# A change to a kernel

A Trainium2 kernel in raw Bass. Each change is traced through the code before it is run; then its result is given, and at the end why.

## The inputs

From the reference program:

~~~python
D_MODEL = 1024
BATCH = 1
SEQ = 512
DEPTH = 1
MIX_WIDTH = D_MODEL
CONV_WIDTH = D_MODEL // 2
CONV_GROUPS = 8
CONV_GROUP_DIM = CONV_WIDTH // CONV_GROUPS
CONV_KSIZE = 31
GMLP_WIDTH = MIX_WIDTH - CONV_WIDTH
GMLP_HEADS = 8
GMLP_HEAD_DIM = GMLP_WIDTH // GMLP_HEADS
CHUNK = 128
N_GROUPS = 4
EXPERTS_PER_GROUP = 8
N_EXPERTS = N_GROUPS * EXPERTS_PER_GROUP
TOP_K_INNER = 2
D_EXPERT = D_MODEL // 4
N_MOD = 6
EPS = 1e-6
kernel_name = "hybrid_conv_gmlp_hmoe_block"
_drawn_inputs = setup_inputs
def setup_inputs(seed: int = 0) -> dict:
    key = jax.random.key(seed)
    ks = jax.random.split(key, 24)
    f32 = jnp.float32
    L, D = DEPTH, D_MODEL
    n = lambda k, shape, s: jax.random.normal(k, shape, f32) * s
    return {
        "x": n(ks[0], (BATCH, SEQ, D), 1.0),
        "c": n(ks[1], (BATCH, D), 1.0),
        "w_ada": n(ks[2], (L, D, N_MOD * D), 0.5 * D ** -0.5),
        "b_ada": n(ks[3], (L, N_MOD * D), 0.01),
        "g_mix": 1.0 + n(ks[4], (L, D), 0.02),
        "w_in": n(ks[5], (L, D, 2 * MIX_WIDTH), D ** -0.5),
        "conv_w": n(ks[6], (L, CONV_KSIZE, CONV_WIDTH), CONV_KSIZE ** -0.5),
        "conv_b": n(ks[7], (L, CONV_WIDTH), 0.01),
        "conv_ln_g": 1.0 + n(ks[8], (L, CONV_GROUPS, CONV_GROUP_DIM), 0.02),
        "conv_ln_b": n(ks[9], (L, CONV_GROUPS, CONV_GROUP_DIM), 0.01),
        "sgu_ln_g": 1.0 + n(ks[10], (L, GMLP_HEADS, GMLP_HEAD_DIM), 0.02),
        "sgu_ln_b": n(ks[11], (L, GMLP_HEADS, GMLP_HEAD_DIM), 0.01),
        "sgu_w": n(ks[12], (L, GMLP_HEADS, CHUNK, CHUNK), CHUNK ** -0.5),
        "sgu_b": 1.0 + n(ks[13], (L, GMLP_HEADS, CHUNK), 0.1),
        "w_out": n(ks[14], (L, MIX_WIDTH, D), MIX_WIDTH ** -0.5),
        "g_ffn": 1.0 + n(ks[15], (L, D), 0.02),
        "w_coarse": n(ks[16], (L, D, N_GROUPS), D ** -0.5),
        "b_coarse": n(ks[17], (L, N_GROUPS), 0.01),
        "w_fine": n(ks[18], (L, N_GROUPS, D, EXPERTS_PER_GROUP), D ** -0.5),
        "b_fine": n(ks[19], (L, N_GROUPS, EXPERTS_PER_GROUP), 0.01),
        "w_gate": n(ks[20], (L, N_EXPERTS, D, D_EXPERT), D ** -0.5),
        "w_up": n(ks[21], (L, N_EXPERTS, D, D_EXPERT), D ** -0.5),
        "w_down": n(ks[22], (L, N_EXPERTS, D_EXPERT, D), D_EXPERT ** -0.5),
        "g_final": 1.0 + n(ks[23], (D,), 0.02),
    }
def setup_inputs(seed=0):
    import zlib
    import numpy as np
    out = dict(_drawn_inputs(seed))
    spreads = {}
    factors = {'b_ada': 4.465,
     'g_mix': 7.957,
     'conv_b': 8.0,
     'conv_ln_g': 8.0,
     'conv_ln_b': 64.0,
     'sgu_ln_g': 8.0,
     'sgu_ln_b': 8.0,
     'sgu_b': 3.194,
     'g_ffn': 5.961,
     'b_coarse': 8.0,
     'b_fine': 8.0,
     'g_final': 8.541}
    for name, (base, spread) in spreads.items():
        noise = np.random.default_rng([zlib.crc32(name.encode()), seed]).standard_normal(out[name].shape)
        drawn = base * np.exp(spread * noise) if base else spread * noise
        out[name] = __import__('jax').numpy.asarray(drawn.astype(out[name].dtype))
    for name, factor in factors.items():
        out[name] = (out[name] * factor).astype(out[name].dtype)
    return out
~~~

## The kernel

This version passes the check below. Parts that the changes do not touch are left out, as marked.

~~~python
from contextlib import ExitStack, contextmanager
import concourse.bass as bass
from concourse import mybir
P = 128
F32 = mybir.dt.float32
F16 = mybir.dt.float16
I32 = mybir.dt.int32
U32 = mybir.dt.uint32
ALU = mybir.AluOpType
ACT = mybir.ActivationFunctionType
AX_X = mybir.AxisListType.X
def build_block(nc, x, c, w_ada, b_ada, g_mix, w_in, conv_w, conv_b, conv_ln_g, conv_ln_b,
                sgu_ln_g, sgu_ln_b, sgu_w, sgu_b, w_out, g_ffn, w_coarse, b_coarse,
                w_fine, b_fine, w_gate, w_up, w_down, g_final, out):
    S, D = x.shape[1], x.shape[2]
    KC = D // P
    T = S // P
    CW = conv_w.shape[2]
    CT = CW // P
    TAPS = conv_w.shape[1]
    PAD = TAPS - 1
    HEADS = sgu_w.shape[1]
    HD = CW // HEADS
    G = w_coarse.shape[2]
    EG = w_fine.shape[3]
    NE = G * EG
# ... lines 27 to 29 left out
    HALF = D // 2
    SLOTS = 64
    NR = G + NE
    EPS = 1e-6
    RING = 6
    N_CONST = 6
    SLOT_W = 2 * KC * DE + FC * D
    GU_W = 2 * KC * DE
# ... lines 38 to 46 stand in the diff
    with ExitStack() as ctx:
        def sb(name, shape, dt=F32):
            return ctx.enter_context(nc.sbuf_tensor(name, shape, dt))
        def sem(name):
            return ctx.enter_context(nc.semaphore(name))
        ps = ctx.enter_context(nc.psum_tensor("ps", [P, 8, HALF], F32))
        ring = sb("ring", [P, RING * SLOT_W])
        work = sb("work", [P, 12288])
        x_sb = sb("x_sb", [P, T, D])
        mod2 = sb("mod2", [P, HALF])
        ident = sb("ident", [P, P])
        ones = sb("ones", [P, P])
        group_mean = sb("group_mean", [P, P])
        slot_iota = sb("slot_iota", [P, P])
        before16 = sb("before16", [P, P], F16)
        ones16 = sb("ones16", [P, P], F16)
        w_router = sb("w_router", [P, KC, NR])
        conv_c = sb("conv_c", [P, CT, NV])
        b_router = sb("b_router", [P, NR])
        c_col = sb("c_col", [P, KC])
        logits = sb("logits", [P, T, NR])
        gffn_col = sb("gffn_col", [P, KC])
        mod1_nat = sb("mod1_nat", [P, 2, KC])
        mod_col = sb("mod_col", [P, 2, KC])
# ... lines 71 to 77 stand in the diff
            return ring[:, off:off + n]
        def ada_buf(b):
            return ring_at(b * ROUND, ROUND)
        o = ADA_BUFS * ROUND
        bada_sb = ring_at(o, ROUNDS * HALF).rearrange("p (r n) -> p r n", r=ROUNDS)
        c_rep = ring_at(o + ROUNDS * HALF, KC * 32).rearrange("p (k m) -> p k m", k=KC)
        o = 2 * SLOT_W
        win_u = ring_at(o, KC * CW).rearrange("p (k n) -> p k n", k=KC)
        win_v = ring_at(o + 4096, KC * CW).rearrange("p (k n) -> p k n", k=KC)
        h_t = ring_at(o + 8192, KC * S).rearrange("p (k n) -> p k n", k=KC)
# ... lines 88 to 98 left out
        xn2 = ring_at(o + 8192, 2 * D).rearrange("p (b k n) -> p b k n", b=2, k=KC)
        gt1b = ring_at(o + 11264, D)
        wout_sb = work[:, 0:8192].rearrange("p (m n) -> p m n", m=KC)
        y_cat = work[:, 8192:12288].rearrange("p (m n) -> p m n", m=KC)
        xn = work[:, 0:4096].rearrange("p (t n) -> p t n", t=T)
        sig = work[:, 4096:5120].rearrange("p (b n) -> p b n", b=2)
        w_sgu_raw = work[:, 5120:6144].rearrange("p (h n) -> p h n", h=HEADS)
        conv_raw = work[0:NV, 6144:6656]
        fine_raw = work[:, 6656:6912].rearrange("p (g k e) -> p g k e", g=G, k=KC)
        coarse_raw = work[:, 6912:6944].rearrange("p (k g) -> p k g", k=KC)
# ... lines 109 to 121 stand in the diff
            return a if dt == F32 else a.bitcast(dt)
        coarse8 = rt(T * 8).rearrange("p (t n) -> p t n", t=T)
        top_c = rt(T * 8).rearrange("p (t n) -> p t n", t=T)
        top_ci = rt(T * 8, U32).rearrange("p (t n) -> p t n", t=T)
        c_exp = rt(T * 8).rearrange("p (t n) -> p t n", t=T)
        neg_max = rt(T)
        p_grp = rt(T)
        grp = rt(T)
        grp_hot = rt(T * G).rearrange("p (t g) -> p t g", t=T)
        fine_m = rt(T * NE).rearrange("p (t g e) -> p t g e", t=T, g=G)
        fine_s = rt(T * EG).rearrange("p (t e) -> p t e", t=T)
        top_f = rt(T * 8).rearrange("p (t n) -> p t n", t=T)
        top_fi = rt(T * 8, U32).rearrange("p (t n) -> p t n", t=T)
        gate_k = rt(2 * T).rearrange("p (k t) -> p k t", k=2)
        expert_k = rt(2 * T).rearrange("p (k t) -> p k t", k=2)
        e_diff = rt(T)
        hot0 = rt(T * NE).rearrange("p (t e) -> p t e", t=T)
        hot1 = rt(T * NE).rearrange("p (t e) -> p t e", t=T)
# ... lines 140 to 160 stand in the diff
        consts_in = sem("consts_in")
        norm_ready = sem("norm_ready")
        bada_in = sem("bada_in")
# ... lines 164 to 167 left out
        expert_in = [sem(f"expert_in{r}") for r in range(RING)]
# ... lines 169 to 226 left out
        c_exp_ready = sem("c_exp_ready")
        diff_ready = sem("diff_ready")
        diff_exp = sem("diff_exp")
# ... lines 230 to 232 left out
        places_ready = sem("places_ready")
        routed = sem("routed")
        picks_ready = sem("picks_ready")
        rows_found = sem("rows_found")
        rows_ready = sem("rows_ready")
        gathered = [sem(f"gathered{b}") for b in range(XG)]
        xg_turned = sem("xg_turned")
# ... lines 240 to 245 left out
        down_done = sem("down_done")
        y_ready = sem("y_ready")
        scattered = [sem(f"scattered{b}") for b in range(2)]
# ... lines 249 to 261 left out
        ov_down = sem("ov_down")
        ov_y = sem("ov_y")
# ... lines 264 to 266 left out
        tokens_here = sem("tokens_here")
        all_scattered = sem("all_scattered")
        gfin_in = sem("gfin_in")
# ... lines 270 to 279 stand in the diff
        out_rows = out.rearrange("b (t p) d -> (b t) p d", p=P)
        ada_v = w_ada.rearrange("l (p k) n -> (l p) k n", k=KC)
        win_dram = w_in.rearrange("l (k p) n -> (l p) k n", k=KC)
# ... lines 283 to 288 left out
        def load_expert(eng, e, slot, done):
# ... lines 290 to 303 left out
        def _(sp):
            for t in range(T):
                sp.dma_start(x_sb[:, t, :], x_rows[t]).then_inc(x_in[t], 16)
            def ada_unit(n):
                b = n % ADA_BUFS
                if n >= ADA_BUFS:
                    sp.wait_ge(ada_used, n - ADA_BUFS + 1)
                r, k = n // KC, n % KC
                sp.dma_start(ada_buf(b), ada_v[:, k, r * ROUND:(r + 1) * ROUND]).then_inc(ada_in[b], 16)
            for n in range(KC):
                ada_unit(n)
            for q, dst, first in ((0, win_a, 0), (1, win_g, CW), (3, win_v, 3 * CW), (2, win_u, 2 * CW)):
                sp.dma_start(dst, win_dram[:, :, first:first + CW]).then_inc(win_in[q], 16)
            for n in range(KC, ROUNDS * KC):
                ada_unit(n)
            sp.wait_ge(z_done, 2 * CT)
            for h in range(HEADS):
                rows = slice(HD * (h % 2), HD * (h % 2) + HD)
                sp.dma_start(sgu_b_row[rows, h // 2, :], sgu_b[0, h:h + 1, :].to_broadcast([HD, P])
                             ).then_inc(sgu_rows_in, 16)
            sp.wait_ge(glu_ready, CT)
            sp.wait_ge(sgu_w_ready, 2)
            sp.wait_ge(router_packed, 1)
            sp.wait_ge(gt1_spread, 2)
            sp.wait_ge(mod_cols_in[0], 32)
            sp.dma_start(wout_sb, wout_dram).then_inc(wout_in, 16)
            sp.wait_ge(ada_used, ROUNDS * KC)
            sp.wait_ge(mod_rows_ready, ROUNDS)
            load_expert(sp, 0, 0, expert_in[0])
            load_expert(sp, 1, 1, expert_in[1])
            sp.wait_ge(z_done, 2 * CT + CT + T)
            load_expert(sp, 2, 2, expert_in[2])
            load_expert(sp, 3, 3, expert_in[3])
            sp.wait_ge(conv_out, CT)
            sp.wait_ge(sgu_out, CT)
            load_expert(sp, 4, 4, expert_in[4])
            sp.wait_ge(xn2_turned, T)
            for b in range(2):
                sp.wait_ge(xn2_stored[b], 16 * T // 2)
            sp.wait_ge(x2_ready, 2 * T)
            load_expert(sp, 5, 5, expert_in[5])
            with sp.Fori(0, (NE - RING) // RING) as i:
                for r in range(RING):
                    e = RING + RING * i + r
                    sp.wait_ge(down_done, RING * i + r + 1)
                    load_expert(sp, e, r, expert_in[r])
            for e in range(NE - NE % RING, NE):
                sp.wait_ge(down_done, e - RING + 1)
                load_expert(sp, e, e % RING, expert_in[e % RING])
            sp.wait_ge(all_scattered, 1)
            back = y_rows.rearrange("(h k t p) n -> t k p h n", h=2, k=2, p=P)
# ... lines 355 to 363 stand in the diff
            done = [0]
            def link(ins):
                ins.then_inc(pool_order, 1)
                done[0] += 1
                pool.wait_ge(pool_order, done[0])
# ... lines 369 to 387 left out
            slot_i = slot_iota[:].bitcast(I32)
            link(pool.iota(slot_i, pattern=[[0, 2], [1, SLOTS]], base=0, channel_multiplier=0))
            link(pool.tensor_copy(slot_iota[:], slot_i))
# ... lines 391 to 398 stand in the diff
            for g in range(G):
                copied = pool.tensor_copy(w_router[:, :, G + g * EG:G + (g + 1) * EG], fine_raw[:, g])
                if g < G - 1:
                    link(copied)
            copied.then_inc(router_packed, 1)
            pool.wait_ge(mix_done, 2 * T)
            pool.tensor_copy(row_vals[:, :, :, 0], tok_id[:].unsqueeze(2).to_broadcast([P, T, NE])
                             ).then_inc(rows_from, 1)
# ... lines 407 to 431 stand in the diff
                with extra_blocks(pool, e) as n:
                    pool.wait_ge(ov_rows, n + 1)
                    pool.sem_inc(pool_go, 1)
                    pool.indirect_dma_start(
                        xg_x[0:SLOTS].rearrange("p k n -> p (k n)"), None, xn_rows,
                        bass.IndirectOffsetOnAxis(row_idx_x[0:SLOTS, 0:1], 0),
                        bounds_check=S - 1, oob_is_err=False).then_inc(ov_gathered, 16)
                    pool.wait_ge(ov_y, n + 1)
                    pool.sem_inc(pool_go, 1)
                    pool.indirect_dma_start(
                        y_rows, bass.IndirectOffsetOnAxis(row_idx_x[:, 1:2], 0), y_exp_x, None,
# ... lines 443 to 464 stand in the diff
        @block.scalar
        def _(act):
            done = [0]
            def link(ins):
                ins.then_inc(act_order, 1)
                done[0] += 1
                act.wait_ge(act_order, done[0])
# ... lines 472 to 486 left out
            ):
                act.dma_start(dst, src).then_inc(consts_in, 16)
# ... lines 489 to 491 left out
            for t in range(T):
                act.wait_ge(x_in[t], 16)
                link(act.activation(xn[:, t, :], x_sb[:, t, :], ACT.Square, accum_out=stat[:, 0, t:t + 1]))
                act.activation(stat[:, 1, t:t + 1], stat[:, 0, t:t + 1], ACT.Sqrt, bias=eps_col[:],
                               scale=1.0 / D).then_inc(x_root, 1)
            act.wait_ge(xn_turned, 1)
            for k in range(1, KC, 2):
                act.copy(h_t[:, k, :], ps[:, k, :]).then_inc(xnt_ready_act, 1)
# ... lines 500 to 507 left out
            for k in range(1, KC, 2):
                act.activation(h_t[:, k, :], h_t[:, k, :], ACT.Identity, bias=mod1_nat[:, 0, k:k + 1],
                               scale=a1_col[:, k:k + 1]).then_inc(h_act, 1)
# ... lines 511 to 515 left out
            def ln_square(n):
# ... lines 517 to 519 left out
                act.activation(ln_sq, ln_yc[:, n % 2, :], ACT.Square).then_inc(ln_squared, 1)
# ... lines 521 to 525 left out
            def v_scale(n):
                act.wait_ge(ln_normed, n + 1)
                act.activation(v_t[:, n, :], v_t[:, n, :], ACT.Identity, bias=conv_c[:, n, TAPS + 4:TAPS + 5],
                               scale=conv_c[:, n, TAPS + 3:TAPS + 4]).then_inc(v_scaled, 1)
# ... lines 530 to 533 left out
            for n in range(2 * CT, 4 * CT):
                act.wait_ge(z_done, n + 1)
                dst = v_t[:, n - 2 * CT, :] if n < 3 * CT else y_cat[:, n - 2 * CT, :]
                act.activation(dst, ps[:, n % 4, :], ACT.Gelu_apprx_tanh).then_inc(gelu_ready, 1)
# ... lines 538 to 545 left out
                if 9 <= n < 11:
                    act.wait_ge(gt1_spread, n - 8)
                    act.copy(gt1b[:, (n - 9) * HALF:(n - 8) * HALF], ps[:, 7, :]).then_inc(gt1_ready, 1)
# ... lines 549 to 556 left out
            for i in range(CT):
                act.wait_ge(ln_normed, CT + i + 1)
                act.activation(y_cat[:, i, :], y_cat[:, i, :], ACT.Silu, bias=conv_c[:, i, TAPS + 2:TAPS + 3],
                               scale=conv_c[:, i, TAPS + 1:TAPS + 2]).then_inc(conv_out, 1)
            def norm2(t):
# ... lines 562 to 567 left out
                act.activation(stat[:, 3, t:t + 1], stat[:, 2, t:t + 1], ACT.Sqrt, bias=eps_col[:],
                               scale=1.0 / D).then_inc(x2_root, 1)
                act.wait_ge(xn2_ready, t + 1)
                act.dma_start(xn_rows[t * P:(t + 1) * P, :], row).then_inc(xn2_stored[t % 2], 16)
            def h2_out(t):
                act.wait_ge(xn2_turned, t + 1)
                act.wait_ge(a2_ready, 1)
                for k in range(KC // 2, KC):
                    act.activation(y_cat[:, k, t * P:(t + 1) * P], ps[:, 4 + k // 4, (k % 4) * P:(k % 4 + 1) * P],
                                   ACT.Identity, bias=mod_col[:, 0, k:k + 1], scale=a2_col[:, k:k + 1]
# ... lines 578 to 584 left out
            for t in range(T):
                act.activation(c_exp[:, t, 0:G], logits[:, t, 0:G], ACT.Exp, bias=neg_max[:, t:t + 1],
# ... lines 587 to 592 stand in the diff
                    last = act.activation(dst[:, k, :], ps[:, bank, k * SLOTS:(k + 1) * SLOTS], ACT.Identity,
                                          bias=mod_col[:, 0, k:k + 1], scale=a2_col[:, k:k + 1])
                last.then_inc(got, 1)
# ... lines 596 to 604 stand in the diff
                        act.wait_ge(gate_up_done, e)
                    turn_out(xt[:, 1 - b2], 1 - b2, xg_turned, e + 2, xt_ready)
# ... lines 607 to 650 stand in the diff
            def link(ins):
                ins.then_inc(dve_order, 1)
                done[0] += 1
                dve.wait_ge(dve_order, done[0])
            dve.wait_ge(c_act_ready, 1)
            dve.tensor_copy(c_rep, c_col[:].unsqueeze(2).to_broadcast([P, KC, 32])).then_inc(c_rep_ready, 1)
            for t in range(T):
                dve.wait_ge(x_root, t + 1)
                link(dve.reciprocal(stat[:, 6, t:t + 1], stat[:, 1, t:t + 1]))
# ... lines 660 to 664 left out
            def mod_rows(r, rows, bank):
                dve.wait_ge(ada_used, KC * (r + 1))
                dve.tensor_tensor(rows, ps[:, bank, :], bada_sb[:, r, :], ALU.add).then_inc(mod_rows_ready, 1)
# ... lines 668 to 678 left out
            dve.scalar_tensor_tensor(a1_col[:].rearrange("p (h j) -> p h j", h=2),
                                     mod1_nat[:, 1, :].rearrange("p (h j) -> p h j", h=2), 1.0,
                                     conv_c[:, :, TAPS + 5:TAPS + 7].rearrange("p j h -> p h j"),
                                     ALU.add, ALU.mult).then_inc(a1_ready, 1)
            dve.wait_ge(a1_ready, 1)
            dve.wait_ge(xnt_ready_dve, KC // 2)
            for k in range(0, KC, 2):
                dve.tensor_scalar(h_t[:, k, :], h_t[:, k, :], a1_col[:, k:k + 1], mod1_nat[:, 0, k:k + 1],
                                  ALU.mult, ALU.add).then_inc(h_dve, 1)
# ... lines 688 to 708 left out
            def ln_centre(n):
                src = v_t[:, n, :] if n < CT else y_cat[:, n - CT, :]
                dve.wait_ge(ln_mean, n + 1)
                dve.tensor_tensor(ln_yc[:, n % 2, :], src, ps[:, 5, :], ALU.subtract).then_inc(ln_centred, 1)
            def ln_norm(n):
                dst = v_t[:, n, :] if n < CT else y_cat[:, n - CT, :]
                dve.wait_ge(ln_rooted, n + 1)
                dve.reciprocal(ln_root, ln_root).then_inc(ln_rstd, 1)
                dve.wait_ge(ln_rstd, n + 1)
                dve.tensor_tensor(dst, ln_yc[:, n % 2, :], ln_root, ALU.mult).then_inc(ln_normed, 1)
            def sgu_weights(j):
                dve.wait_ge(sgu_w_turned, j + 1)
                dve.tensor_tensor(w_sgu_t[:, 4 * j:4 * j + 4, :],
                                  ps[:, 7, :].rearrange("p (h n) -> p h n", h=4),
                                  tri.unsqueeze(1).to_broadcast([P, 4, P]), ALU.mult).then_inc(sgu_w_ready, 1)
# ... lines 724 to 749 left out
            for i in range(CT):
                dve.wait_ge(sgu_mixed, 1)
                dve.wait_ge(sgu_rows_in, 16 * HEADS)
                bank = ps[:, i, :].rearrange("p (c n) -> p c n", c=T)
# ... lines 754 to 765 left out
            def residual(t):
                for h in range(2):
                    bank = 2 * (t % 2) + h
# ... lines 769 to 776 left out
                dve.tensor_scalar(xn2[:, t % 2], x_sb[:, t, :].rearrange("p (n k) -> p k n", k=KC),
                                  stat[:, 7, t:t + 1], None, ALU.mult).then_inc(xn2_ready, 1)
# ... lines 779 to 803 left out
            dve.tensor_scalar(neg_max, top_c[:, :, 0], -1.0, None, ALU.mult).then_inc(neg_max_ready, 1)
# ... lines 805 to 817 left out
            dve.tensor_tensor(e_diff, top_f[:, :, 1], top_f[:, :, 0], ALU.subtract).then_inc(diff_ready, 1)
# ... lines 819 to 830 left out
            dve.tensor_tensor(hot16, hot0, hot1, ALU.add).then_inc(hot_ready, 1)
# ... lines 832 to 837 left out
            link(dve.scalar_tensor_tensor(place, ps[:, 7, 0:T * NE].rearrange("p (t e) -> p t e", t=T), 1.0, hot16,
                                          ALU.add, ALU.mult))
            link(dve.tensor_scalar(place, place, -1.0, None, ALU.add))
            dve.tensor_copy(blocks_f[:, 1, :], ps[:, 7, T * NE:T * NE + NE]).then_inc(places_ready, 1)
            iota_b = slot_iota[:].unsqueeze(1).to_broadcast([P, T, P])
            def pick(e, dst, got):
                dve.tensor_tensor(dst, iota_b, place[:, :, bass.ds(e, 1)].to_broadcast([P, T, P]),
# ... lines 845 to 868 stand in the diff
                    dve.tensor_scalar(past, past, -float(SLOTS), None, ALU.add).then_inc(ov_place, 1)
                    dve.wait_ge(ov_place, n + 1)
                    pick(e, picks_x, ov_picks)
                    dve.wait_ge(ov_free, n + 1)
# ... lines 873 to 924 stand in the diff
            for t in range(T):
                pe.wait_ge(xn_ready, t + 1)
# ... lines 927 to 930 left out
            def ada(n, bank):
# ... lines 932 to 952 left out
            def z_tile(n):
                bank = n % 4
# ... lines 955 to 1045 left out
            def mix(t, h):
                bank = 2 * (t % 2) + h
# ... lines 1048 to 1080 left out
                turn_xn2(t - 2)
                mix(t, 1)
                route(t - 2)
# ... lines 1084 to 1089 stand in the diff
                return pe.matmul(ps[:, 7, tiles.start * NE:tiles.stop * NE], lhs,
                                 hot16[:, t, :].unsqueeze(1).to_broadcast([P, n, NE]), start=False,
                                 stop=(t == T - 1), skip_group_check=True)
            pe.matmul(ps[:, 7, 0:T * NE], before16[:], hot16.rearrange("p t e -> p (t e)"), start=True, stop=False,
# ... lines 1094 to 1099 left out
            def find_rows(e, src, got):
                for t in range(T):
                    last = pe.matmul(ps[:, 7, 0:2], src[:, t, :],
                                     row_vals[:, t, bass.ds(e, 1), :].rearrange("p o v -> p (o v)"),
                                     start=(t == 0), stop=(t == T - 1), skip_group_check=True)
                last.then_inc(got, 1)
            def turn(src, bank, got):
                pe.sem_inc(tokens_here, 1)
                for k in range(KC):
                    last = pe.transpose(ps[:, bank, k * SLOTS:(k + 1) * SLOTS], src[0:SLOTS, k, :],
                                        ident[0:SLOTS, 0:SLOTS])
                last.then_inc(got, 1)
            def gate_up(src, bank, slot, got):
# ... lines 1113 to 1118 left out
                last.then_inc(got, 1)
            def turn_hidden(src, got):
                pe.transpose(ps[:, 4, 0:P], src, ident[:]).then_inc(got, 1)
            def down(src, bank, slot, got):
                w = ring[:, slot * SLOT_W + GU_W:(slot + 1) * SLOT_W].rearrange("p (c n) -> p c n", c=FC)
                for f in range(FC):
                    for j in range(2):
                        last = pe.matmul(ps[SLOTS * j:SLOTS * (j + 1), bank, :], src[:, f * SLOTS:(f + 1) * SLOTS],
# ... lines 1127 to 1142 stand in the diff
                pe.wait_ge(expert_in[slot], weights)
                gate_up(xt[:, b2], 2 + b2, slot, gate_up_done)
                if not first:
                    if y_free:
                        pe.wait_ge(y_ready, e - 2)
                    pe.wait_ge(hid_t_ready, e)
                    down(hid_t[:, 1 - b2], 6 - b2, (slot - 1) % RING, down_done)
                pe.wait_ge(hid_ready, e + 1)
                turn_hidden(hid[:, b2, :], hid_turned)
                with extra_blocks(pe, e) as n:
                    pe.wait_ge(hid_t_ready, e + 1)
                    if find:
                        pe.wait_ge(rows_ready, e + AHEAD + 1)
                    if y_free or b2 == 0 and not first:
                        pe.wait_ge(y_ready, e - 1)
                    pe.wait_ge(ov_picks, n + 1)
                    find_rows(e, picks_x, ov_found)
                    pe.wait_ge(ov_gathered, 16 * n + 16)
                    turn(xg_x, b2, ov_turned)
                    pe.wait_ge(ov_xt, n + 1)
                    gate_up(xt_x, 3 - b2, slot, ov_gate_up)
                    pe.wait_ge(ov_hid, n + 1)
                    turn_hidden(hid_x, ov_hid_turned)
                    pe.wait_ge(ov_hid_t, n + 1)
                    down(hid_t_x, 5 + b2, slot, ov_down)
                    pe.wait_ge(ov_y, n + 1)
                    pe.sem_inc(ov_passed, 1)
            pe.wait_ge(places_ready, 1)
            for e in range(AHEAD):
                pe.wait_ge(picks_ready, e + 1)
                if e:
# ... lines 1174 to 1198 stand in the diff
def kernel(**inputs):
    import numpy as _np
    import concourse.bacc as _bacc
# ... lines 1202 to 1214 left out
~~~

## The check

Each version is built for the chip and then run in the instruction-level simulator with its race detector on. The run must end, and the outputs must be finite and agree with the reference within bounds. A version can fail by a data race, a semaphore race, a deadlock, NaN or inf, wrong values, a read of memory that it has not written, or a refusal by the build. The simulator fills memory that was never written with NaN and refuses most reads of bytes that still belong to an earlier tile.

## Change 1, to the kernel above

~~~diff
--- before.py
+++ after.py
@@ -38,9 +38,10 @@
     ADA_BUFS = 5
     ROUND = 4 * HALF
     ROUNDS = w_ada.shape[2] // ROUND
-    AHEAD = 3
+    AHEAD = 4
     OOB = 2 * S * 2
-    XG = 3
+    XG = 4
+    ROWS = 12
     assert (S, D, CW, HD, NE, DE, OOB) == (512, 1024, 512, 64, 32, 256, 2048)
     xn_rows = nc.dram_tensor("xn_rows", [S, D], F32).ap()
     y_rows = nc.dram_tensor("y_rows", [2 * 2 * S, HALF], F32).ap()
@@ -71,7 +72,7 @@
         a1_col = sb("a1_col", [P, KC])
         a2_col = sb("a2_col", [P, KC])
         eps_col = sb("eps_col", [P, 1])
-        row_off = sb("row_off", [P, 1])
+        row_off = sb("row_off", [P, 2])
         tok_id = sb("tok_id", [P, T])
         stat = sb("stat", [P, 8, T])
         def ring_at(off, n):
@@ -109,13 +110,7 @@
         tri = work[:, 6944:7072]
         mod01 = work[:, 0:2 * HALF].rearrange("p (r n) -> p r n", r=2)
         xg = work[:, 0:XG * D].rearrange("p (b k n) -> p b k n", b=XG, k=KC)
-        xt = work[:, 3072:4096].rearrange("p (b k n) -> p b k n", b=2, k=KC)
-        gate_act = work[:, 4096:4352].rearrange("p (b n) -> p b n", b=2)
-        hid = work[:, 4352:4608].rearrange("p (b n) -> p b n", b=2)
-        hid_t = work[:, 4608:4864].rearrange("p (b n) -> p b n", b=2)
-        y_exp = work[:, 4864:5888].rearrange("p (b n) -> p b n", b=2)
-        picks = work[:, 5888:6400].bitcast(F16).rearrange("p (b t n) -> p b t n", b=2, t=T)
-        o = [6400]
+        o = [XG * D]
         def rt(n, dt=F32):
             a = work[:, o[0]:o[0] + n]
             o[0] += n
@@ -140,21 +135,28 @@
         place = rt(T * NE).rearrange("p (t e) -> p t e", t=T)
         hot16 = rt(T * NE // 2, F16).rearrange("p (t e) -> p t e", t=T)
         row_vals = rt(T * NE, F16).rearrange("p (t e v) -> p t e v", t=T, v=2)
-        row_idx = rt(2 * RING, U32).rearrange("p (b v) -> p b v", v=2)
+        row_idx = rt(2 * ROWS, U32).rearrange("p (b v) -> p b v", v=2)
         blocks_f = rt(2 * NE).rearrange("p (v e) -> p v e", v=2)
         block_info = rt(2 * NE, I32).rearrange("p (v e) -> p v e", v=2)
         row_idx_x = rt(2, U32)
+        assert o[0] <= 8192
+        xt = rt(D).rearrange("p (b k n) -> p b k n", b=2, k=KC)
+        gate_act = rt(2 * P).rearrange("p (b n) -> p b n", b=2)
+        hid = rt(2 * P).rearrange("p (b n) -> p b n", b=2)
+        hid_t = rt(2 * P).rearrange("p (b n) -> p b n", b=2)
+        y_exp = rt(2 * HALF).rearrange("p (b n) -> p b n", b=2)
+        picks = rt(T * P, F16).rearrange("p (b t n) -> p b t n", b=2, t=T)
         xg_x = rt(D).rearrange("p (k n) -> p k n", k=KC)
         xt_x = rt(KC * SLOTS).rearrange("p (k n) -> p k n", k=KC)
         gate_act_x, hid_x, hid_t_x = rt(P), rt(P), rt(P)
         y_exp_x = rt(HALF)
+        gt2_exp = rt(HALF)
         picks_x = rt(T * P // 2, F16).rearrange("p (t n) -> p t n", t=T)
         assert o[0] <= 12288
+        print("WORK", o[0])
         y_back = ring_at(0, T * 2 * D).rearrange("p (t k h n) -> p t k h n", t=T, k=2, h=2)
-        acc = ring_at(T * 2 * D, 2 * D).rearrange("p (b n) -> p b n", b=2)
-        gt2b = ring_at(T * 2 * D + 2 * D, D)
-        gfin = ring_at(T * 2 * D + 3 * D, D)
-        sq_junk = ring_at(T * 2 * D + 4 * D, D)
+        acc = ring_at(T * 2 * D, T * D).rearrange("p (t n) -> p t n", t=T)
+        gfin = ring_at(T * 3 * D, D)
         x_in = [sem(f"x_in{t}") for t in range(T)]
         c_in = sem("c_in")
         rows_in = sem("rows_in")
@@ -270,10 +272,11 @@
         gt2_spread = sem("gt2_spread")
         gt2_ready = sem("gt2_ready")
         y_in = [sem(f"y_in{t}") for t in range(T)]
-        y0_scaled = sem("y0_scaled")
         x3_ready = sem("x3_ready")
         x3_squared = sem("x3_squared")
         x3_root = sem("x3_root")
+        x3_rstd = sem("x3_rstd")
+        x3_normed = sem("x3_normed")
         out_ready = sem("out_ready")
         out_stored = sem("out_stored")
         x_rows = x.rearrange("b (t p) d -> (b t) p d", p=P)
@@ -355,9 +358,11 @@
             for t in range(T):
                 for k in range(2):
                     sp.dma_start(y_back[:, t, k], back[t, k]).then_inc(y_in[t], 16)
+            sp.dma_start(gfin, g_final.rearrange("(o d) -> o d", o=1).to_broadcast([P, D])
+                         ).then_inc(gfin_in, 16)
             for t in range(T):
                 sp.wait_ge(out_ready, t + 1)
-                sp.dma_start(out_rows[t], x_sb[:, t, :]).then_inc(out_stored, 16)
+                sp.dma_start(out_rows[t], acc[:, t, :]).then_inc(out_stored, 16)
             sp.wait_ge(out_stored, 16 * T)
         @block.gpsimd
         def _(pool):
@@ -391,8 +396,8 @@
             tok_i = tok_id[:].bitcast(I32)
             link(pool.iota(tok_i, pattern=[[P, T]], base=-OOB, channel_multiplier=1))
             link(pool.tensor_copy(tok_id[:], tok_i))
-            link(pool.memset(row_off[0:SLOTS, :], float(OOB)))
-            link(pool.memset(row_off[SLOTS:P, :], float(OOB + 2 * S)))
+            link(pool.memset(row_off[:], float(OOB)))
+            link(pool.memset(row_off[SLOTS:P, 1:2], float(OOB + 2 * S)))
             pool.memset(y_pad[:, :, 0:PAD], 0.0).then_inc(pool_consts, 1)
             pool.wait_ge(consts_in, 16 * N_CONST)
             link(pool.tensor_copy(w_router[:, :, 0:G], coarse_raw))
@@ -407,25 +412,25 @@
             link(pool.memset(xg, 0.0))
             pool.wait_ge(logits_done, T)
             link(pool.memset(xg_x, 0.0))
-            def gather(e, b3, b6, wait_buffer):
+            def gather(e, b, r, wait_buffer):
                 pool.wait_ge(rows_ready, e + 1)
                 if wait_buffer:
                     pool.wait_ge(xg_turned, e - XG + 1)
                 pool.sem_inc(pool_go, 1)
                 pool.indirect_dma_start(
-                    xg[0:SLOTS, b3].rearrange("p k n -> p (k n)"), None, xn_rows,
-                    bass.IndirectOffsetOnAxis(row_idx[0:SLOTS, b6, 0:1], 0),
-                    bounds_check=S - 1, oob_is_err=False).then_inc(gathered[b3], 16)
-            def scatter(e, b2, b6):
+                    xg[0:SLOTS, b].rearrange("p k n -> p (k n)"), None, xn_rows,
+                    bass.IndirectOffsetOnAxis(row_idx[0:SLOTS, r, 0:1], 0),
+                    bounds_check=S - 1, oob_is_err=False).then_inc(gathered[b], 16)
+            def scatter(e, b2, r):
                 pool.wait_ge(y_ready, e + 1)
                 pool.sem_inc(pool_go, 1)
                 pool.indirect_dma_start(
-                    y_rows, bass.IndirectOffsetOnAxis(row_idx[:, b6, 1:2], 0), y_exp[:, b2], None,
+                    y_rows, bass.IndirectOffsetOnAxis(row_idx[:, r, 1:2], 0), y_exp[:, b2], None,
                     bounds_check=4 * S - 1, oob_is_err=False).then_inc(scattered[b2], 16)
             for b in range(2):
                 pool.wait_ge(xn2_stored[b], 16 * T // 2)
             for e in range(AHEAD + 1):
-                gather(e, e % XG, e % RING, e >= XG)
+                gather(e, e % XG, e % ROWS, e >= XG)
             pool.sem_inc(ov_free, 1)
             pool.wait_ge(routed, 1)
             def extra(e):
@@ -443,22 +448,22 @@
                         bounds_check=4 * S - 1, oob_is_err=False).then_inc(ov_scattered, 16)
                     pool.wait_ge(ov_scattered, 16 * n + 16)
                     pool.sem_inc(ov_free, 1)
-            for e in range(0, 2):
+            for e in range(2):
                 if e:
-                    gather(e + AHEAD, (e + AHEAD) % XG, (e + AHEAD) % RING, True)
+                    gather(e + AHEAD, (e + AHEAD) % XG, (e + AHEAD) % ROWS, e + AHEAD >= XG)
                 extra(e)
-                scatter(e, e % 2, e % RING)
-            with pool.Fori(0, 4) as i:
-                for r in range(RING):
-                    e = 2 + RING * i + r
-                    gather(e + AHEAD, (2 + r + AHEAD) % XG, (2 + r + AHEAD) % RING, True)
+                scatter(e, e % 2, e % ROWS)
+            with pool.Fori(0, 2) as i:
+                for r in range(ROWS):
+                    e = 2 + ROWS * i + r
+                    gather(e + AHEAD, (2 + r + AHEAD) % XG, (2 + r + AHEAD) % ROWS, True)
                     extra(e)
-                    scatter(e, r % 2, (2 + r) % RING)
-            for e in range(NE - RING, NE):
+                    scatter(e, r % 2, (2 + r) % ROWS)
+            for e in range(2 + 2 * ROWS, NE):
                 if e + AHEAD < NE:
-                    gather(e + AHEAD, (e + AHEAD) % XG, (e + AHEAD) % RING, True)
+                    gather(e + AHEAD, (e + AHEAD) % XG, (e + AHEAD) % ROWS, True)
                 extra(e)
-                scatter(e, e % 2, e % RING)
+                scatter(e, e % 2, e % ROWS)
             for b in range(2):
                 pool.wait_ge(scattered[b], 16 * NE // 2)
             pool.sem_inc(all_scattered, 1)
@@ -587,6 +592,8 @@
                                accum_out=p_grp[:, t:t + 1]).then_inc(c_exp_ready, 1)
             act.wait_ge(diff_ready, 1)
             act.activation(e_diff, e_diff, ACT.Exp).then_inc(diff_exp, 1)
+            act.wait_ge(gt2_spread, 1)
+            act.copy(gt2_exp, ps[:, 0, :]).then_inc(gt2_ready, 1)
             def turn_out(dst, bank, used, at, got):
                 act.wait_ge(used, at)
                 for k in range(KC):
@@ -596,9 +603,6 @@
             def silu(dst, bank, used, at, got):
                 act.wait_ge(used, at)
                 act.activation(dst, ps[:, bank, 0:P], ACT.Silu).then_inc(got, 1)
-            def y_out(dst, bank, used, at, got):
-                act.wait_ge(used, at)
-                act.copy(dst, ps[:, bank, :]).then_inc(got, 1)
             def expert_step(e, b2, first, last):
                 if not last:
                     if not first:
@@ -607,44 +611,24 @@
                 if not first:
                     act.wait_ge(hid_ready, e)
                 silu(gate_act[:, b2, :], 2 + b2, gate_up_done, e + 1, silu_ready)
-                if not first:
-                    y_out(y_exp[:, 1 - b2, :], 6 - b2, down_done, e, y_ready)
                 with extra_blocks(act, e) as n:
                     turn_out(xt_x, b2, ov_turned, n + 1, ov_xt)
                     silu(gate_act_x, 3 - b2, ov_gate_up, n + 1, ov_silu)
-                    y_out(y_exp_x, 5 + b2, ov_down, n + 1, ov_y)
             turn_out(xt[:, 0], 0, xg_turned, 1, xt_ready)
             act.wait_ge(routed, 1)
             expert_step(0, 0, True, False)
-            for e in (1, 2):
-                expert_step(e, e % 2, False, False)
-            with act.Fori(0, 4) as i:
+            with act.Fori(0, 5) as i:
                 for r in range(RING):
-                    e = 3 + RING * i + r
-                    act.wait_ge(scattered[r % 2], 16 * (3 * i + r // 2 + 1))
-                    expert_step(e, (1 + r) % 2, False, False)
-            for e in range(3 + 4 * RING, NE + 1):
-                act.wait_ge(scattered[(e - 3) % 2], 16 * ((e - 3) // 2 + 1))
-                if e < NE:
-                    expert_step(e, e % 2, False, e == NE - 1)
-                else:
-                    y_out(y_exp[:, 1, :], 6, down_done, NE, y_ready)
-            act.wait_ge(down_done, NE)
-            act.dma_start(gfin, g_final.rearrange("(o d) -> o d", o=1).to_broadcast([P, D])
-                          ).then_inc(gfin_in, 16)
-            act.wait_ge(gt2_spread, 1)
-            link(act.copy(gt2b[:, 0:HALF], ps[:, 0, :]))
-            act.copy(gt2b[:, HALF:D], ps[:, 1, :]).then_inc(gt2_ready, 1)
-            for t in range(T):
-                act.wait_ge(y_in[t], 32)
-                if t >= 2:
-                    act.wait_ge(x3_ready, t - 1)
-                act.activation(acc[:, t % 2, :], y_back[:, t, 0].rearrange("p h n -> p (h n)"), ACT.Copy,
-                               scale=gate_k[:, 0, t:t + 1]).then_inc(y0_scaled, 1)
-                act.wait_ge(x3_ready, t + 1)
-                link(act.activation(sq_junk, x_sb[:, t, :], ACT.Square, accum_out=stat[:, 4, t:t + 1]))
+                    expert_step(1 + RING * i + r, (1 + r) % 2, False, False)
+            expert_step(NE - 1, (NE - 1) % 2, False, True)
+            for t in range(T):
+                act.wait_ge(x3_ready, 2 * t + 2)
+                link(act.activation(acc[:, t, :], x_sb[:, t, :], ACT.Square, accum_out=stat[:, 4, t:t + 1]))
                 act.activation(stat[:, 5, t:t + 1], stat[:, 4, t:t + 1], ACT.Sqrt, bias=eps_col[:],
                                scale=1.0 / D).then_inc(x3_root, 1)
+                act.wait_ge(x3_rstd, t + 1)
+                act.activation(acc[:, t, :], x_sb[:, t, :], ACT.Copy, scale=stat[:, 6, t:t + 1]
+                               ).then_inc(x3_normed, 1)
         @block.vector
         def _(dve):
             done = [0]
@@ -845,24 +829,29 @@
                                   ALU.is_equal).then_inc(got, 1)
             def rows(dst, used, at, got):
                 dve.wait_ge(used, at)
-                dve.tensor_scalar(dst, ps[:, 7, 0:2], row_off[:], None, ALU.add).then_inc(got, 1)
+                dve.tensor_tensor(dst, ps[:, 7, 0:2], row_off[:], ALU.add).then_inc(got, 1)
             def hidden(dst, act_in, bank, used, at, got):
                 dve.wait_ge(used, at)
                 dve.tensor_tensor(dst, act_in, ps[:, bank, P:2 * P], ALU.mult).then_inc(got, 1)
             def hidden_t(dst, used, at, got):
                 dve.wait_ge(used, at)
                 dve.tensor_copy(dst, ps[:, 4, 0:P]).then_inc(got, 1)
-            def step(e, b2, b6, first, pick_next, rows_next):
+            def y_out(dst, bank, used, at, got):
+                dve.wait_ge(used, at)
+                dve.tensor_tensor(dst, ps[:, bank, :], gt2_exp, ALU.mult).then_inc(got, 1)
+            def step(e, b2, r, first, pick_next, rows_next, scat):
                 if pick_next:
                     dve.wait_ge(rows_found, e + AHEAD)
-                    pick(e + AHEAD + 1, picks[:, b2], picks_ready)
+                    pick(e + AHEAD + 1, picks[:, 1 - b2], picks_ready)
                 if rows_next:
-                    rows(row_idx[:, b6, :], rows_found, e + AHEAD + 1, rows_ready)
-                if not first:
+                    rows(row_idx[:, r, :], rows_found, e + AHEAD + 1, rows_ready)
+                if first < 2:
                     dve.wait_ge(hid_turned, e - 1)
                 hidden(hid[:, b2, :], gate_act[:, b2, :], 2 + b2, silu_ready, e + 1, hid_ready)
-                if not first:
-                    dve.wait_ge(down_done, e - 1)
+                if first < 3:
+                    if scat is not None:
+                        dve.wait_ge(*scat)
+                    y_out(y_exp[:, 1 - b2, :], 6 - b2, down_done, e, y_ready)
                 hidden_t(hid_t[:, b2, :], hid_turned, e + 1, hid_t_ready)
                 with extra_blocks(dve, e) as n:
                     past = place[:, :, bass.ds(e, 1)]
@@ -873,52 +862,42 @@
                     rows(row_idx_x, ov_found, n + 1, ov_rows)
                     hidden(hid_x, gate_act_x, 3 - b2, ov_silu, n + 1, ov_hid)
                     hidden_t(hid_t_x, ov_hid_turned, n + 1, ov_hid_t)
-            for e in range(AHEAD + 1):
-                if e >= 2:
-                    dve.wait_ge(rows_found, e - 1)
-                pick(e, picks[:, e % 2], picks_ready)
-                if e >= 1:
-                    rows(row_idx[:, e - 1, :], rows_found, e, rows_ready)
-            info = block_info[:, 0, :]
-            dve.wait_ge(places_ready, 1)
-            link(dve.tensor_scalar(info, blocks_f[:, 1, :], float(SLOTS - 1), None, ALU.add))
-            link(dve.tensor_scalar(info, info, 6, None, ALU.logical_shift_right))
-            link(dve.tensor_scalar(blocks_f[:, 0, :], info, -1.0, 0.0, ALU.add, ALU.max))
-            link(dve.tensor_tensor_scan(blocks_f[:, 1, :], blocks_f[:, 0, :], blocks_f[:, 0, :], 0.0,
-                                        ALU.add, ALU.bypass))
-            dve.tensor_tensor(block_info[:, 1, :], blocks_f[:, 1, :], blocks_f[:, 0, :], ALU.subtract
-                              ).then_inc(routed, 1)
-            dve.wait_ge(c_exp_ready, T)
-            dve.wait_ge(diff_exp, 1)
-            link(dve.reciprocal(p_grp, p_grp))
-            link(dve.tensor_scalar(grp, e_diff, 1.0, None, ALU.add))
-            link(dve.reciprocal(grp, grp))
-            link(dve.tensor_tensor(gate_k[:, 0, :], grp, p_grp, ALU.mult))
-            link(dve.tensor_tensor(gate_k[:, 1, :], gate_k[:, 0, :], e_diff, ALU.mult))
-            dve.wait_ge(routed, 1)
+                    y_out(y_exp_x, 5 + b2, ov_down, n + 1, ov_y)
+            dve.wait_ge(gt2_ready, 1)
             for e in range(3):
-                step(e, e % 2, (e + AHEAD) % RING, e < 2, True, True)
-            with dve.Fori(0, 4) as i:
-                for r in range(RING):
-                    dve.wait_ge(scattered[r % 2], 16 * (3 * i + r // 2 + 1))
-                    step(3 + RING * i + r, (3 + r) % 2, (3 + r + AHEAD) % RING, False, True, True)
-            for e in range(3 + 4 * RING, NE):
-                if e + AHEAD < NE:
-                    dve.wait_ge(scattered[(e - 3) % 2], 16 * ((e - 3) // 2 + 1))
-                step(e, e % 2, (e + AHEAD) % RING, False, e + AHEAD + 1 < NE, e + AHEAD < NE)
-            dve.wait_ge(gt2_ready, 1)
-            dve.wait_ge(gfin_in, 16)
-            for t in range(T):
-                a = acc[:, t % 2, :]
-                dve.wait_ge(y0_scaled, t + 1)
-                link(dve.scalar_tensor_tensor(a, y_back[:, t, 1].rearrange("p h n -> p (h n)"),
-                                              gate_k[:, 1, t:t + 1], a, ALU.mult, ALU.add))
-                link(dve.tensor_tensor(a, a, gt2b, ALU.mult))
-                dve.tensor_tensor(x_sb[:, t, :], x_sb[:, t, :], a, ALU.add).then_inc(x3_ready, 1)
+                step(e, e % 2, (e + AHEAD) % ROWS, 3 - e, True, True, None)
+            with dve.Fori(0, 2) as i:
+                for r in range(ROWS):
+                    step(3 + ROWS * i + r, (3 + r) % 2, (3 + r + AHEAD) % ROWS, 0, True, True,
+                         (scattered[r % 2], 16 * (ROWS // 2 * i + r // 2 + 1)))
+            for e in range(3 + 2 * ROWS, NE):
+                step(e, e % 2, (e + AHEAD) % ROWS, 0, e + AHEAD + 1 < NE, e + AHEAD < NE,
+                     (scattered[(e - 3) % 2], 16 * ((e - 3) // 2 + 1)))
+            dve.wait_ge(scattered[(NE - 3) % 2], 16 * ((NE - 3) // 2 + 1))
+            y_out(y_exp[:, (NE - 1) % 2, :], 6, down_done, NE, y_ready)
+            def gated(t):
+                for k in range(2):
+                    dve.wait_ge(y_in[t], 32)
+                    if k:
+                        dve.wait_ge(x3_ready, 2 * t + 1)
+                    dve.scalar_tensor_tensor(x_sb[:, t, :], y_back[:, t, k].rearrange("p h n -> p (h n)"),
+                                             gate_k[:, k, t:t + 1], x_sb[:, t, :], ALU.mult, ALU.add
+                                             ).then_inc(x3_ready, 1)
+            def rstd3(t):
                 dve.wait_ge(x3_root, t + 1)
-                link(dve.reciprocal(stat[:, 6, t:t + 1], stat[:, 5, t:t + 1]))
-                dve.scalar_tensor_tensor(x_sb[:, t, :], x_sb[:, t, :], stat[:, 6, t:t + 1], gfin,
-                                         ALU.mult, ALU.mult).then_inc(out_ready, 1)
+                dve.reciprocal(stat[:, 6, t:t + 1], stat[:, 5, t:t + 1]).then_inc(x3_rstd, 1)
+            def final(t):
+                dve.wait_ge(x3_normed, t + 1)
+                dve.wait_ge(gfin_in, 16)
+                dve.tensor_tensor(acc[:, t, :], acc[:, t, :], gfin, ALU.mult).then_inc(out_ready, 1)
+            gated(0)
+            for t in range(T):
+                if t + 1 < T:
+                    gated(t + 1)
+                rstd3(t)
+                if t >= 1:
+                    final(t - 1)
+            final(T - 1)
         @block.tensor
         def _(pe):
             pe.wait_ge(norm_ready, 1)
@@ -1084,6 +1063,11 @@
             for t in range(T - 2, T):
                 turn_xn2(t)
                 route(t)
+            for j in range(2):
+                q = 32 * (2 + j)
+                last = pe.matmul(ps[SLOTS * j:SLOTS * (j + 1), 0, :], ones[q:q + 1, 0:SLOTS], mod2[q:q + 1, :],
+                                 start=True, stop=True)
+            last.then_inc(gt2_spread, 1)
             pe.wait_ge(hot_ready, 1)
             def count(tiles, lhs, t):
                 n = tiles.stop - tiles.start
@@ -1127,16 +1111,16 @@
                                          w[:, f, j * HALF:(j + 1) * HALF], start=(f == 0), stop=(f == FC - 1),
                                          skip_group_check=True)
                 last.then_inc(got, 1)
-            def step(e, b2, slot, b3, tokens, weights, first, y_free, find, nxt):
+            def step(e, b2, slot, bg, tokens, weights, first, y_free, find, nxt):
                 if find:
                     pe.wait_ge(picks_ready, e + AHEAD + 1)
                     pe.wait_ge(rows_ready, e + AHEAD)
-                    find_rows(e + AHEAD, picks[:, 1 - b2], rows_found)
+                    find_rows(e + AHEAD, picks[:, b2], rows_found)
                 if nxt:
                     if not first:
                         pe.wait_ge(xt_ready, e)
-                    pe.wait_ge(gathered[b3], tokens)
-                    turn(xg[:, b3], 1 - b2, xg_turned)
+                    pe.wait_ge(gathered[bg], tokens)
+                    turn(xg[:, bg], 1 - b2, xg_turned)
                 pe.wait_ge(xt_ready, e + 1)
                 if not first:
                     pe.wait_ge(hid_ready, e)
@@ -1174,25 +1158,22 @@
                     pe.wait_ge(rows_ready, e)
                 find_rows(e, picks[:, e % 2], rows_found)
             pe.wait_ge(gathered[0], 16)
+            pe.wait_ge(gt2_ready, 1)
             turn(xg[:, 0], 0, xg_turned)
             pe.wait_ge(routed, 1)
             for e in range(3):
                 step(e, e % 2, e, (e + 1) % XG, 16 * ((e + 1) // XG + 1), 48, e == 0, False, True, True)
-            with pe.Fori(0, 4) as i:
-                for r in range(RING):
-                    s = (3 + r) % RING
-                    step(3 + RING * i + r, (1 + r) % 2, s, (4 + r) % XG, 16 * (2 * i + (4 + r) // XG + 1),
-                         48 * (i + (3 + r) // RING + 1), False, True, True, True)
+            with pe.Fori(0, 2) as i:
+                for r in range(2 * RING):
+                    step(3 + 2 * RING * i + r, (1 + r) % 2, (3 + r) % RING, (4 + r) % XG,
+                         16 * (2 * RING // XG * i + (4 + r) // XG + 1), 48 * (2 * i + (3 + r) // RING + 1),
+                         False, True, True, True)
             for e in range(3 + 4 * RING, NE):
                 step(e, e % 2, e % RING, (e + 1) % XG, 16 * ((e + 1) // XG + 1), 48 * (e // RING + 1),
                      False, True, e + AHEAD < NE, e + 1 < NE)
             pe.wait_ge(y_ready, NE - 2)
             pe.wait_ge(hid_t_ready, NE)
             down(hid_t[:, (NE - 1) % 2], 6, (NE - 1) % RING, down_done)
-            for j in range(2):
-                q = 32 * (2 + j)
-                last = pe.matmul(ps[:, j, :], ones[q:q + 1, :], mod2[q:q + 1, :], start=True, stop=True)
-            last.then_inc(gt2_spread, 1)
 _INS = ["x", "c", "w_ada", "b_ada", "g_mix", "w_in", "conv_w", "conv_b", "conv_ln_g", "conv_ln_b",
         "sgu_ln_g", "sgu_ln_b", "sgu_w", "sgu_b", "w_out", "g_ffn", "w_coarse", "b_coarse",
         "w_fine", "b_fine", "w_gate", "w_up", "w_down", "g_final"]
~~~

### Trace

1. The diff, in order.
- Constants: `AHEAD` goes 3 to 4, `XG` 3 to 4, and `ROWS = 12` is new.
- `row_off` widens to `[P, 2]`.
- `work` layout: the `rt` allocator starts at `XG * D`. `xt`, `gate_act`, `hid`, `hid_t`, `y_exp` and `picks` move behind the routing tiles. `gt2_exp` is new.
- `acc` becomes four tiles. `gt2b` and `sq_junk` go, and `gfin` moves.
- Semaphores: `y0_scaled` goes; `x3_rstd` and `x3_normed` come.
- SP loads `gfin` after the `y_back` loads and stores `acc`.
- Pool: the `row_off` memsets change, and gather and scatter index `row_idx` modulo 12, with a loop of 2 × 12.
- ACT: `gt2_exp` is copied from bank 0, `y_out` leaves ACT, and the tail is rewritten.
- DVE: `rows` becomes a `tensor_tensor`, `y_out` arrives, and `step` gets `scat`. The whole block from `for e in range(AHEAD + 1):` to `dve.wait_ge(routed, 1)` is removed, `dve.wait_ge(gt2_ready, 1)` is added, and the tail is rewritten.
- PE: the gate-2 spread moves before `hot_ready` into bank 0, `step` uses `picks[:, b2]`, and the loop becomes 2 × 12.

2. Space in `work`, in words. The start is 4096. The first group is 4 × 32 (`coarse8` to `c_exp`), 3 × 4, 16, 128, 32, 32, 32, 8, 8, 4, 128, 128, which is 656. The second group is 128 + 64 + 128 + 24 + 64 + 64 + 2 = 474. The sum is 5226, so `assert o[0] <= 8192` holds. The expert buffers add 1024 + 3 × 256 + 1024 + 512 = 3328, giving 8554. The extra buffers add 1024 + 512 + 384 + 512 + 512 + 256 = 3200, giving 11754. The limit is 12288 words and 534 words (2136 bytes) remain, so the assert passes. `picks` has 512 words, or 1024 fp16 elements, equal to 2 × 4 × 128.

3. Does the final layout in `ring` fit? `y_back` is 4 × 2 × 1024 = 8192 words, `acc` is 4096 from 8192, and `gfin` takes 12288 to 13312. `SLOT_W` is 2·8·256 + 2·1024 = 6144 and the ring holds 36864 words. There is room.

4. The new operands. `rows` reads `ps[:, 7, 0:2]` and `row_off[:]`, which is one PSUM input and one SBUF input. The Trainium skill's PSUM page allows one PSUM tensor input for a Vector instruction. `y_out` has the same form with `gt2_exp`. Both are legal.

5. The early spread: `pe.matmul(ps[SLOTS * j:SLOTS * (j + 1), 0, :], ones[q:q + 1, 0:SLOTS], mod2[q:q + 1, :], ...)`. Rows 64 and 96 go to output partitions 0–63 and 64–127, so the start partitions are multiples of 32. Could the residual of tile 2 still be reading bank 0? `mix(2, h)` uses banks 0 and 1. `turn_xn2(2)` precedes the spread on PE and needs `xn2`, which DVE forms after the residual of that tile, though its waits are left out. The write of `mod2` rows 64 and 96 is in lines left out, so this stays unverified. `gt2_exp` lies at 10986 to 11498, over the old `y_cat`. The last route matmuls read that earlier on PE, and PE matmuls complete in program order before the one that increments `gt2_spread`, so the ACT copy comes later.

6. What did the removed DVE block do? It contained:
`pick(e, picks[:, e % 2], picks_ready)` for e = 0 to `AHEAD`,
`rows(row_idx[:, e - 1, :], rows_found, e, rows_ready)`,
the `block_info` chain ending `.then_inc(routed, 1)`, and
`link(dve.tensor_tensor(gate_k[:, 0, :], grp, p_grp, ALU.mult))` with its neighbour for `gate_k[:, 1, :]`.
Is the block put back elsewhere? The hunk headers decide. After hunk `-607,44 +611,24` old line 651 is new 635, an offset of −16, and the next hunk is `-845 +829`, again −16, so nothing is inserted between them. That hunk leaves an offset of −11, and `-873 +862` agrees. Hunk `-873,52 +862,42` ends at −21, and `-1084 +1063` agrees. All new lines of those hunks are visible, and none holds an initial pick loop, a `routed` increment or a write of `gate_k`.

7. Trace of the DVE stream after its unchanged part. It defines `pick`, `rows`, `hidden`, `hidden_t`, `y_out` and `step`, waits `gt2_ready >= 1`, then calls `step(0, 0, 4, 3, True, True, None)`. PE issues the spread before `hot_ready`, ACT has the `gt2_spread` wait after `diff_exp`, and DVE produces `diff_ready` earlier. So `gt2_ready` reaches 1 and DVE passes that wait. The first instruction of the step is `dve.wait_ge(rows_found, e + AHEAD)`, which is `rows_found >= 4`.

8. Who raises `rows_found`? On PE, `for e in range(AHEAD): pe.wait_ge(picks_ready, e + 1)` comes before `find_rows(e, picks[:, e % 2], rows_found)`. For e = 0 it needs `picks_ready >= 1`. `picks_ready` is raised only through `pick(..., picks_ready)`, and the single remaining call is `pick(e + AHEAD + 1, picks[:, 1 - b2], picks_ready)`, which stands after the wait for `rows_found >= 4`. PE waits at `picks_ready` = 0, DVE waits at `rows_found` = 0, and each needs the other first.

9. Could left-out code supply the increments? `pick` is defined after all the left-out DVE lines of the stream, and from there on every line is printed or in the diff. A hidden increment of `picks_ready` on another engine would have let PE read `picks` early in the passing version, where the printed initial loop gave exactly `AHEAD + 1` picks. The printed lines therefore leave no producer.

10. The other engines. Pool stops in `gather(0, ...)` at `pool.wait_ge(rows_ready, 1)`, since `rows` also sits behind the DVE wait. ACT stops in `turn_out(xt[:, 0], 0, xg_turned, 1, xt_ready)`, and would stop next at `act.wait_ge(routed, 1)`, whose increment is gone too. SP stops at `sp.wait_ge(down_done, 1)` in the weight loop. Nothing breaks the cycle.

11. Remaining places, briefly. In the last part `gated(t)` would read `gate_k`, which no printed line writes now, but that code is never reached. The rotation itself looks consistent: in step 0 DVE picks expert 5 into `picks[:, 1]`, matching PE reading expert 5 from `picks[:, b2]` with b2 = 1 in its step 1. `row_idx` slot (3 + r + 4) % 12 agrees with Pool's (2 + r + 4) % 12 one trip later, since the base e differs by one. None of this is met before the hang.

12. Weighing. Layout and operands give no reason for a build refusal. The early `mod2` read is a possible earlier fault, and its ordering is in unseen lines. The missing prologue stops the kernel on every schedule: PE at `picks_ready >= 1`, DVE at `rows_found >= 4`. The expectation is a hang at the start of the expert phase.

Verdict before the run: it deadlocks (chance of passing: 2 in 100).

### Result

The version deadlocked.

~~~text
DeadlockException: Deadlock detected!
simulate(): machine quiescent with 25 timeline(s) still parked — deadlock:
  core 0 I-1912: parked on SemWait { wait: SyncWait { sync_type: semaphore, id: 201, ant_name: Some("xg_turned"), wait_mode: sem_ge_imm, wait_value: Some(1), wait_reg: None }, receive_overhead_ns: 8 }
  core 0 I-2987: parked on SemWait { wait: SyncWait { sync_type: semaphore, id: 195, ant_name: Some("rows_found"), wait_mode: sem_ge_imm, wait_value: Some(4), wait_reg: None }, receive_overhead_ns: 7 }
[cut]
~~~

## Trying a fix

Steps 6, 8 and 10 found this fault. I-2987 waits for `rows_found` 4, the first wait of DVE's `step(0, ...)`; I-1912 waits for `xg_turned` 1, ACT's first `turn_out`. The message is cut. The removed DVE prologue must return whole, with `routed` and `gate_k`.

~~~diff
--- before.py
+++ after.py
@@ -864,4 +864,27 @@
                     hidden_t(hid_t_x, ov_hid_turned, n + 1, ov_hid_t)
                     y_out(y_exp_x, 5 + b2, ov_down, n + 1, ov_y)
+            for e in range(AHEAD + 1):
+                if e >= 2:
+                    dve.wait_ge(rows_found, e - 1)
+                pick(e, picks[:, e % 2], picks_ready)
+                if e >= 1:
+                    rows(row_idx[:, e - 1, :], rows_found, e, rows_ready)
+            info = block_info[:, 0, :]
+            dve.wait_ge(places_ready, 1)
+            link(dve.tensor_scalar(info, blocks_f[:, 1, :], float(SLOTS - 1), None, ALU.add))
+            link(dve.tensor_scalar(info, info, 6, None, ALU.logical_shift_right))
+            link(dve.tensor_scalar(blocks_f[:, 0, :], info, -1.0, 0.0, ALU.add, ALU.max))
+            link(dve.tensor_tensor_scan(blocks_f[:, 1, :], blocks_f[:, 0, :], blocks_f[:, 0, :], 0.0,
+                                        ALU.add, ALU.bypass))
+            dve.tensor_tensor(block_info[:, 1, :], blocks_f[:, 1, :], blocks_f[:, 0, :], ALU.subtract
+                              ).then_inc(routed, 1)
+            dve.wait_ge(c_exp_ready, T)
+            dve.wait_ge(diff_exp, 1)
+            link(dve.reciprocal(p_grp, p_grp))
+            link(dve.tensor_scalar(grp, e_diff, 1.0, None, ALU.add))
+            link(dve.reciprocal(grp, grp))
+            link(dve.tensor_tensor(gate_k[:, 0, :], grp, p_grp, ALU.mult))
+            link(dve.tensor_tensor(gate_k[:, 1, :], gate_k[:, 0, :], e_diff, ALU.mult))
+            dve.wait_ge(routed, 1)
             dve.wait_ge(gt2_ready, 1)
             for e in range(3):
~~~

With `AHEAD` = 4 the loop makes picks 0 to 4 and rows 0 to 3. PE's four searches then raise `rows_found` to 4, and its step 0 finds expert 4 in `picks[:, 0]`, while DVE picks expert 5 into `picks[:, 1]`. The twelve `row_idx` slots and the scatter counts agree. The risk is a hidden fault: the early read of `mod2`, or the tiles moved over `y_cat`, whose waits partly stand in left-out lines. Chance of passing: 85 in 100.

The patched version passed the check.

The pass confirms that the restored prologue breaks the cycle and that the forecast's risks, the early `mod2` read and the tiles over `y_cat`, do no harm in the simulator; the patched version was not run on a chip. The patch cures the fault, since real producers return, and gives up no part of the change. No run tested the `gate_k` or `routed` lines apart from the pick loop.

## Why change 1 failed

A wait needs an increment that does not itself depend on that wait. The rule comes from the code and the message. The printed part of the message shows the DVE and ACT waits; that PE waits at `picks_ready >= 1` is read from the code. Before the change the printed prologue made the first picks and rows ahead of the first `step`. The kernel's own semaphores form the cycle, so a chip would hang too; the Trainium skill's page "Debugging Trainium Hangs" names unsatisfiable semaphore waits as a cause.

The trace in hindsight. The verdict before the run was right. Steps 6 to 8 decided it: the hunk offsets showed that nothing was reinserted, and the two waits closed the cycle. The sums in step 2 recount to 5226, 8554 and 11754 words, with 534 left. Step 5 left the write of `mod2` open because its lines are left out. The patched version keeps that early spread and passed, so the doubt is settled for the simulator. The park on `rows_found` also shows that DVE got past `gt2_ready`, as step 7 argued. Step 9 leaned on an inference about unseen increments, which the result supports. Step 11's unwritten `gate_k` is a second fault that the hang hid; the restored lines write it again.

To carry over. When a rewrite replaces a loop and the prologue above it, list every semaphore and buffer that the deleted prologue produced. Find for each wait enough increments that do not depend on that wait, and for each buffer a write that is ordered before its first read.
